# A change to a kernel

A Trainium2 kernel in raw Bass. Each change is traced through the code before it is run; then its result is given, and at the end why.

## The inputs

From the reference program:

~~~python
D_MODEL = 1024
BATCH = 1
SEQ = 512
DEPTH = 2
GRID_W = 64
CTX_LEN = 256
D_MIX = D_MODEL
D_RWKV = D_MIX // 4
RWKV_HEAD_DIM = 64
RWKV_HEADS = D_RWKV // RWKV_HEAD_DIM
DECAY_LORA = 64
ICL_LORA = 64
D_CONV = D_MIX // 4
CONV_WIDTH = 3
D_ATTN = D_MIX // 2
DIFF_HEAD_DIM = 64
DIFF_V_DIM = 2 * DIFF_HEAD_DIM
DIFF_HEADS = D_ATTN // DIFF_V_DIM
Q_BLOCK = 128
ROPE_THETA = 10000.0
ROPE_AXIS_DIM = DIFF_HEAD_DIM // 2
NORM_EPS = 1e-6
RWKV_GN_EPS = 64e-5
IN_SPLITS = (D_RWKV, D_RWKV, D_RWKV, DECAY_LORA, DECAY_LORA, ICL_LORA, ICL_LORA, D_RWKV,
             D_CONV, D_CONV, D_CONV, D_CONV,
             D_ATTN, D_ATTN, D_ATTN, D_ATTN)
D_IN = 4 * D_RWKV + 2 * DECAY_LORA + 2 * ICL_LORA + 4 * D_CONV + 4 * D_ATTN
CHUNK = 64
N_LEFT_CHUNKS = 8
BAND = (N_LEFT_CHUNKS + 1) * CHUNK
HEAD_DIM = 64
N_HEADS_A = 8
N_HEADS_B = 8
A_W = N_HEADS_A * HEAD_DIM
B_W = N_HEADS_B * HEAD_DIM
MIX_W = A_W + B_W
REL_CLIP = 256
LRU_WIDTH = D_MODEL
LRU_BLOCKS = 4
CONV_WIDTH_2 = 4
def setup_inputs(seed=0):
    out = dict(first_inputs(seed))
    for name, value in second_inputs(seed + 1).items():
        if name != "x":
            out[name + "_2"] = value
    return out
def setup_inputs(seed=0):
    import zlib
    import numpy as np
    out = dict(_drawn_inputs(seed))
    spreads = {}
    factors = {'rwkv_w_up': 5.761,
     'rwkv_ln_g': 3.906,
     'rwkv_ln_b': 30.235,
     'diff_subln_g': 2.734,
     'rg_b_a_2': 58.555,
     'rg_b_i_2': 27.394}
    for name, (base, spread) in spreads.items():
        noise = np.random.default_rng([zlib.crc32(name.encode()), seed]).standard_normal(out[name].shape)
        drawn = base * np.exp(spread * noise) if base else spread * noise
        out[name] = __import__('jax').numpy.asarray(drawn.astype(out[name].dtype))
    for name, factor in factors.items():
        out[name] = (out[name] * factor).astype(out[name].dtype)
    return out
~~~

## The kernel

This version passes the check below. Parts that the changes do not touch are left out, as marked.

~~~python
import itertools
import math
from contextlib import ExitStack
import numpy as np
import concourse.bass as bass
from concourse import mybir
ALU = mybir.AluOpType
ACT = mybir.ActivationFunctionType
AXX = mybir.AxisListType.X
F32 = mybir.dt.float32
F32R = mybir.dt.float32r
P = 128
D = 1024
NB = D // P
SEQ, CTX = 512, 256
TOK = SEQ + CTX
# ... lines 17 to 32 left out
    at, out = start, {}
# ... lines 34 to 39 left out
def constant_columns():
# ... lines 41 to 52 left out
    for d in range(2):
        before = t[:, None] < s[None, :] if d == 0 else t[:, None] > s[None, :]
# ... lines 55 to 76 left out
def build_program(nc, t, out):
    with ExitStack() as ctx:
# ... lines 79 to 88 left out
        hhi = place("hhi", [P, NB, TOK], F32R)
        hlo = place("hlo", [P, NB, TOK], F32R)
        wraw = place("wraw", [P, 2, 8, P])
        at_whi0, at_whi1 = here[0], here[0] + 8 * P * 4
        whi = place("whi", [P, 2, 8, P], F32R)
        at_wlo0, at_wlo1 = here[0], here[0] + 8 * P * 4
        wlo = place("wlo", [P, 2, 8, P], F32R)
        const = place("const", [P, NCONST])
        VC = place("VC", [P, 3, P])
# ... lines 98 to 119 left out
        ident, headones, ones, ident2, pick = cc("ident"), cc("headones"), cc("ones"), cc("ident2"), cc("pick")
        PW = [ctx.enter_context(nc.psum_tensor(f"PW{i}", [P, 1024], F32)) for i in range(4)]
        def bank(i):
            return PW[i // 2][:, (i % 2) * 512:(i % 2) * 512 + 512]
        sems = {}
        def S(name):
            if name not in sems:
                sems[name] = ctx.enter_context(nc.semaphore(name))
            return sems[name]
        totals = {}
        class Signal:
            def __init__(self, name, total):
                self.sem, self.base = S(name), totals.get(name, 0)
                totals[name] = self.base + total
            def at(self, n):
                return self.base + n
        SEGS = {TOK: [(0, 512), (512, TOK)], SEQ: [(0, 512)]}
        stages = []
# ... lines 138 to 178 left out
        def hi_part(act, i, st, u, desc):
            g = i * st["U"] + (st["g0"] + u)
            slot = u % 2
            act.wait_ge(S(f"w_landed{slot}"), (i * (st["U"] // 2) + (st["g0"] // 2 + u // 2)) * 16 + 16)
            wait_pos(act, S("w_used"), g - 1)
            kb = desc[2]
            act.activation(whi[:, slot, 0:kb, :], wraw[:, slot, 0:kb, :], ACT.Copy).then_inc(S("w_hi"), 1)
        def lo_part(dve, i, st, u, desc):
            g = i * st["U"] + (st["g0"] + u)
            slot = u % 2
            dve.wait_ge(S("w_hi"), g + 1)
            kb = desc[2]
            dve.tensor_tensor(wlo[:, slot, 0:kb, :], wraw[:, slot, 0:kb, :], whi[:, slot, 0:kb, :].bitcast(F32),
                              ALU.subtract).then_inc(S("w_split"), 1)
        def in_spare(st, i, u):
            return "spare" in st and isinstance(i, int) and i == 1 and u == 0
        def split_and_evac(eng, which, part, st):
            def do(i, last):
# ... lines 197 to 199 left out
                for u, desc in enumerate(st["body"]):
# ... lines 201 to 208 left out
                    if desc[7] and st["outs"][o][0] == which:
                        eng.wait_ge(S("w_used"), i * st["U"] + (st["g0"] + u + 1))
# ... lines 211 to 216 left out
                    if desc[7] and which == "dve" and "after" in st:
                        st["after"](eng, i, o)
# ... lines 219 to 238 stand in the diff
            def do(i, last):
                if "tail" in st and last:
                    st["tail"]["pe"](pe, st)
                    return
                if "ramp" in st and isinstance(i, int) and i == 0:
# ... lines 244 to 246 left out
                for u, (v, k0, kb, c0, cstep, o, first, fin) in enumerate(st["body"]):
# ... lines 248 to 254 left out
                    pe.wait_ge(S("w_split"), g + 1)
                    spare = in_spare(st, i, u)
                    wh, wl = st["spare"] if spare else (whi[:, u % 2], wlo[:, u % 2])
                    if first and not spare:
                        wait_pos(pe, S(f"evac_done{o % 2}"), i * (st["no"] // 2) + (st["o0"] // 2 + o // 2))
                    rhi, rlo = st["rhs"]
                    for s0, s1 in SEGS[st["ntok"]]:
                        acc = PW[o % 2][:, s0 + SEQ:s1 + SEQ] if spare else PW[o % 2][:, s0:s1]
                        for k in range(kb):
                            if "late" in st and isinstance(i, int) and i == 0 and (u, k) in st["late"]:
                                pe.wait_ge(*st["late"][u, k])
                            if "ready" in st and isinstance(i, int) and i == 0 and u == 0 and s0 == 0:
                                pe.wait_ge(*st["ready"](k))
                            a, b = first and k == 0, fin and k == kb - 1
                            pe.matmul(acc, wh[:, k, :], rhi[:, k0 + k, s0:s1], start=a, stop=False)
                            pe.matmul(acc, wl[:, k, :], rhi[:, k0 + k, s0:s1], start=False, stop=False)
                            last_mm = pe.matmul(acc, wh[:, k, :], rlo[:, k0 + k, s0:s1], start=False, stop=b)
                    last_mm.then_inc(S("w_used"), 1)
            run_turns(pe, st, do)
# ... lines 274 to 281 stand in the diff
                self.segs = []
                for i, u in enumerate(units):
                    for j, (s0, s1) in enumerate(u["segs"]):
                        self.segs.append((i, j, s0, s1, j == len(u["segs"]) - 1))
                n = len(self.segs)
                self.full = Signal("seg_full", sum(not s[4] for s in self.segs))
                self.free = [Signal(f"seg_free{b}", (n + 1 - b) // 2) for b in range(2)]
                self.full_before = [sum(not s[4] for s in self.segs[:i]) for i in range(n)]
                self.where = {(s[0], s[1]): i for i, s in enumerate(self.segs)}
            def chunks(self, u):
                return sum(u_["kb"] if s1 - s0 > 256 else u_["kb"] // 2 for u_ in [self.units[u]]
                           for s0, s1 in u_["segs"])
            def ks(self, i):
                u, j, s0, s1, last = self.segs[i]
# ... lines 296 to 308 stand in the diff
                for k in range(8):
                    e.wait_ge(*self.ready(k))
                    for i, (u, j, s0, s1, last) in enumerate(self.segs[:self.ramp]):
                        acc = bank(i)[:, 0:s1 - s0]
                        e.matmul(acc, whi[:, u, k, :], rhi[:, k, s0:s1], start=k == 0, stop=False)
                        e.matmul(acc, wlo[:, u, k, :], rhi[:, k, s0:s1], start=False, stop=False)
                        ins = e.matmul(acc, whi[:, u, k, :], rlo[:, k, s0:s1], start=False, stop=k == 7)
                        if k == 7 and last:
                            ins.then_inc(S("w_used"), 1)
                        elif k == 7:
                            ins.then_inc(self.full.sem, 1)
                    yield
                for _ in range(self.chunks(0) + self.chunks(1) - 8):
                    yield
# ... lines 323 to 327 left out
            def pe(self, e):
# ... lines 329 to 349 stand in the diff
                            else:
                                ins.then_inc(self.full.sem, 1)
                        yield
# ... lines 353 to 356 left out
            def evac(self, a, i):
                u, j, s0, s1, last = self.segs[i]
                if last:
                    a.wait_ge(S("w_used"), self.st["g0"] + u + 1)
                else:
                    a.wait_ge(self.full.sem, self.full.at(self.full_before[i] + 1))
                self.units[u]["evac"](a, s0, s1, bank(self.bank_of(i))[:, 0:s1 - s0]).then_inc(self.free[i % 2].sem, 1)
            def act(self, a):
                for i, (u, j, s0, s1, last) in enumerate(self.segs):
# ... lines 366 to 372 stand in the diff
                        yield
                self.evac(a, len(self.segs) - 1)
                yield
# ... lines 376 to 382 stand in the diff
                        yield
        def spin(e, i, count):
            for _ in range(count):
                e.matmul(bank(i)[:, 0:P], ones, ident, start=True, stop=True)
# ... lines 387 to 548 left out
        def dve_inputs(dve):
# ... lines 550 to 584 left out
            def low(b):
                dve.wait_ge(rooted.sem, rooted.at(b + 1))
                dve.tensor_tensor(hlo[:, b, :], htmp[:, b % 2, :], hhi[:, b, :].bitcast(F32), ALU.subtract) \
                   .then_inc(low_done.sem, 1)
# ... lines 589 to 635 left out
        def act_inputs(act):
# ... lines 637 to 662 left out
            def rounded(b):
# ... lines 664 to 705 left out
            a.drain()
            return a.activation(dst, work, ACT.Exp, scale=-0.5)
# ... lines 708 to 719 stand in the diff
            def add(eng, i, o):
                if isinstance(i, int) and i == st["iters"] - 1 and o == 1:
# ... lines 722 to 725 left out
                eng.drain().then_inc(added.sem, 1)
# ... lines 727 to 731 left out
                a.preload_act_table_set("natural_log_exp_and_others")
            def all_but_last(e):
# ... lines 734 to 741 stand in the diff
            return (arena(f"sq_{name}", [P, 2, TOK], off=o), arena(f"root_{name}", [P, TOK], off=o + 6 * K1),
                    arena(f"rstd_{name}", [P, TOK], off=o + 9 * K1), arena(f"tmp_{name}", [P, 2, TOK], off=o + 12 * K1))
        def post_norm(name, m, last, ntok, gcol):
            segs = SEGS[ntok]
            _, root, rstd, tmp = norm_buffers("post" + name)
            summed, rooted, xnew = (Signal(f"post_{n_}", c) for n_, c in (("summed", 1), ("rooted", 1), ("x", NB)))
            def act(a):
                a.wait_ge(summed.sem, summed.at(1))
                inverse_root(a, rstd[:, 0:ntok], root[:, 0:ntok], PW[2][:, 0:ntok], D, epsc[:, 0:1]) \
                    .then_inc(rooted.sem, 1)
            def pe(e):
                for s0, s1 in segs:
                    ins = e.matmul(PW[2][:, s0:s1], ones, last[:, s0:s1], start=False, stop=True)
                ins.then_inc(summed.sem, 1)
# ... lines 756 to 769 left out
            return dict(pe=pe, act=act, dve=dve, xnew=xnew)
        class Edge:
            CUT = ((0, SEQ), (SEQ, TOK))
# ... lines 773 to 785 stand in the diff
                def block(u, k, s0, s1):
                    acc = PW[u][:, s0:s1]
                    e.matmul(acc, whi[:, u, k, :], rhi[:, k, s0:s1], start=k == 0, stop=False)
                    e.matmul(acc, wlo[:, u, k, :], rhi[:, k, s0:s1], start=False, stop=False)
                    return e.matmul(acc, whi[:, u, k, :], rlo[:, k, s0:s1], start=False, stop=k == 7)
                for u in range(2):
                    e.wait_ge(S("w_split"), i * 2 + st["g0"] + u + 1)
# ... lines 793 to 795 left out
                    ins.then_inc(self.multiplied.sem, 1)
                lat, ctx = self.CUT
                e.wait_ge(added.sem, added.at(NB - 1))
                e.matmul(PW[2][:, lat[0]:lat[1]], ones, total[:, lat[0]:lat[1]], start=True, stop=False)
                for u in range(2):
# ... lines 801 to 804 left out
                    ins.then_inc(S("w_used"), 1)
# ... lines 806 to 821 stand in the diff
                    a.wait_ge(self.multiplied.sem, self.multiplied.at(u + 1))
                    a.wait_ge(added.sem, added.at(2 * i + u - 1))
                    out(u, 0)
                a.drain()
                self.act_root1(a, 0)
# ... lines 827 to 833 stand in the diff
                inverse_root(a, self.rstd[:, s0:s1], self.root[:, s0:s1], PW[2][:, s0:s1], D, epsc[:, 0:1]) \
                    .then_inc(self.rooted1.sem, 1)
            def dve_tail(self, v, st):
                i = st["iters"] - 1
# ... lines 838 to 844 stand in the diff
                add(0, added)
                self.lat = self.dve_branch(v, 0)
# ... lines 847 to 863 left out
            def act_square(self, a, s, b):
                s0, s1 = self.CUT[s]
                a.wait_ge(self.xnew.sem, self.xnew.at(NB * s + b + 1))
                if b >= 2:
                    a.wait_ge(self.summed.sem, self.summed.at(NB * s + b - 1))
                a.activation(self.sq[:, b % 2, s0:s1], xT[:, b, s0:s1], ACT.Square).then_inc(self.made.sem, 1)
            def pe_sum(self, e, s, b):
                s0, s1 = self.CUT[s]
                e.wait_ge(self.made.sem, self.made.at(NB * s + b + 1))
                e.matmul(PW[3][:, s0:s1], ones, self.sq[:, b % 2, s0:s1], start=b == 0, stop=b == NB - 1) \
                 .then_inc(self.summed.sem, 1)
# ... lines 875 to 887 left out
            def act_round(self, a, s, b):
                s0, s1 = self.CUT[s]
                a.wait_ge(self.scaled.sem, self.scaled.at(NB * s + b + 1))
                a.activation(hhi[:, b, s0:s1], self.tmp[:, b % 2, s0:s1], ACT.Identity, bias=self.shift(b, s)) \
                 .then_inc(self.rounded.sem, 1)
            def dve_low(self, v, s, b):
                s0, s1 = self.CUT[s]
                v.wait_ge(self.rounded.sem, self.rounded.at(NB * s + b + 1))
                v.scalar_tensor_tensor(out=hlo[:, b, s0:s1], in0=self.tmp[:, b % 2, s0:s1], scalar=self.shift(b, s),
# ... lines 897 to 914 stand in the diff
                lo_part(v, 0, st, 0, st["body"][0])
                lo_part(v, 0, st, 1, st["body"][1])
                for b in range(NB):
                    self.dve_scaled(v, 0, b)
# ... lines 919 to 924 stand in the diff
            ns = len(segs)
            sq, root, rstd, tmp = norm_buffers("pre" + name)
            made, summed, rooted, scaled, rounded, low_done = (
                Signal(f"pre_{n_}", c) for n_, c in (("squares", NB), ("summed", NB), ("rooted", 1),
                                                     ("scaled", NB), ("rounded", NB), ("low", NB)))
            def act(a):
                a.preload_act_table_set("natural_log_exp_and_others")
                for b in range(NB):
                    if xnew:
                        a.wait_ge(xnew.sem, xnew.at(b + 1))
                    if b >= 2:
                        a.wait_ge(summed.sem, summed.at(b - 1))
                    a.activation(sq[:, b % 2, 0:ntok], xT[:, b, 0:ntok], ACT.Square).then_inc(made.sem, 1)
                a.wait_ge(summed.sem, summed.at(NB))
# ... lines 939 to 945 left out
            def pe(e):
                for b in range(NB):
# ... lines 948 to 950 left out
                    ins.then_inc(summed.sem, 1)
                spin(e, 5, 20)
            def dve(v):
                def low(b):
                    v.wait_ge(rounded.sem, rounded.at(b + 1))
                    for s, (s0, s1) in enumerate(segs):
                        ins = v.scalar_tensor_tensor(out=to_lo[:, b, s0:s1], in0=tmp[:, b % 2, s0:s1], scalar=shift(b, s),
                                                     in1=to_hi[:, b, s0:s1].bitcast(F32), op0=ALU.add, op1=ALU.subtract)
                    ins.then_inc(low_done.sem, 1)
                v.wait_ge(rooted.sem, rooted.at(1))
                for b in range(NB):
# ... lines 962 to 967 left out
                    if b:
                        low(b - 1)
# ... lines 970 to 977 stand in the diff
                self.tmp = arena(f"branch_{name}", [P, 2, SEQ], off=65 * K1)
                (self.summed1, self.rooted1, self.xnew, self.squared, self.summed,
# ... lines 980 to 992 stand in the diff
                 .then_inc(self.summed.sem, 1)
# ... lines 994 to 1000 stand in the diff
                     .then_inc(self.rounded.sem, 1)
                    if b >= 4:
                        a.wait_ge(self.summed.sem, self.summed.at(b - 3))
                    a.activation(self.sq[:, b % 4, :], xT[:, b, 0:SEQ], ACT.Square).then_inc(self.squared.sem, 1)
                if "spare" in st:
                    a.wait_ge(S("w_landed0"), (st["g0"] // 2 + 1) * 16 + 16)
                    a.activation(st["spare"][0][:], wraw[:, 0], ACT.Copy).then_inc(S("w_hi"), 1)
# ... lines 1008 to 1017 stand in the diff
                                           in1=xT[:, b, 0:SEQ], op0=ALU.mult, op1=ALU.add).then_inc(self.xnew.sem, 1)
# ... lines 1019 to 1022 left out
                if "spare" in st:
                    v.wait_ge(S("w_hi"), st["g0"] + 3)
                    v.tensor_tensor(st["spare"][1][:], wraw[:, 0], st["spare"][0][:].bitcast(F32), ALU.subtract).then_inc(S("w_split"), 1)
                v.wait_ge(self.rooted.sem, self.rooted.at(1))
            def dve_low(self, v, b):
                v.wait_ge(self.rounded.sem, self.rounded.at(b + 1))
                v.scalar_tensor_tensor(out=self.into[1][:, b, 0:SEQ], in0=xT[:, b, 0:SEQ], scalar=self.gpre(b),
                                       in1=self.into[0][:, b, 0:SEQ].bitcast(F32), op0=ALU.mult, op1=ALU.subtract) \
                 .then_inc(self.low.sem, 1)
            def scale(self, v, dest, acc):
                return v.tensor_tensor(self.halves(dest), self.halves(acc), self.rstd, ALU.mult)
        def split_mix(ntok):
            hr, low_done = Signal("mix_rounded", NB), Signal("mix_low", NB)
            def act(a):
                for b in range(NB):
                    a.activation(hhi[:, b, 0:ntok], mix[:, b, 0:ntok], ACT.Copy).then_inc(hr.sem, 1)
            def dve(v):
                for b in range(NB):
                    v.wait_ge(hr.sem, hr.at(b + 1))
                    v.tensor_tensor(hlo[:, b, 0:ntok], mix[:, b, 0:ntok], hhi[:, b, 0:ntok].bitcast(F32),
                                    ALU.subtract).then_inc(low_done.sem, 1)
            return dict(act=act, dve=dve, ready=lambda k: (low_done.sem, low_done.at(k + 1)))
        def conv_mixer(l, full, before, late=None):
            n = TOK if full else SEQ
            cb = arena(f"cb{l}", [P, 8, TOK])
            edge = None if late else before[0]
            u = arena(f"cu{l}", [P, TOK], off=(24 if late else 66) * K1)
            y = arena(f"cy{l}", [P, TOK], off=(27 if late else 69) * K1)
            w = lambda j, hp: VC[:, l, LROW["conv_w"] + 2 * j + hp:LROW["conv_w"] + 2 * j + hp + 1]
            def put(j, func):
# ... lines 1053 to 1059 stand in the diff
            def dve_conv(v, hp):
                evacuated(v, 4 * hp)
# ... lines 1062 to 1179 left out
        def attention(l, full):
# ... lines 1181 to 1192 left out
            HS = 6 if full else 4
# ... lines 1194 to 1212 left out
            units = []
# ... lines 1214 to 1219 left out
            dense = Dense(f"attn{l}", units, (hhi, hlo))
# ... lines 1221 to 1269 left out
            def pe_values(e, h, is_ctx):
                f = final_of(h, is_ctx)
                last = HS * h + (5 if is_ctx else 3)
# ... lines 1273 to 1384 left out
            def chunks(m):
                nonlocal c
                for _ in range(m):
                    order.append(("unit", c, 0))
                    if c in at_chunk:
                        order.append(at_chunk[c])
                    c += 1
# ... lines 1392 to 1466 left out
        def rwkv(l, full, gates):
# ... lines 1468 to 2128 left out
            NG = len(groups)
# ... lines 2130 to 2132 left out
            rounded, low_done, y_done = Signal("mix_rounded", 6 + NG), Signal("mix_low", 4 + NG), Signal("readout_y", NG)
# ... lines 2134 to 2168 left out
            def pe_tail(e, st):
                rhi, rlo = st["rhs"]
# ... lines 2171 to 2290 left out
        before = []
        in_arena = lambda name, shape, off: arena(name, shape, off=48 * K1 + off)
        for l in range(DEPTH):
# ... lines 2294 to 2296 left out
            if l == 0:
                conv_mixer(l, full, [dict(sp=sp_inputs, pe=pe_inputs, act=act_inputs, dve=dve_inputs, ready=first_ready)],
                           late=True)
# ... lines 2300 to 2304 left out
            st, last, zero = squares_beside(f"{l}", m, in_arena,
                                             lambda ev: plain(f"wout{l}", t["w_out"][l], 0, 8, n, (hhi, hlo), ev))
            rwkv_part["zero"] = zero["dve"]
            if full:
                w = lambda kind, l=l + 1: (lambda b, s: scl[:, 3 * l + kind, 2 * b + s:2 * b + s + 1])
                edge = Edge(f"{l}", m, v(2), w(0), w(1))
# ... lines 2311 to 2313 left out
            if full:
                before = [edge]
        b2 = lambda name, base=0: (lambda b: VC[:, 2, B2ROW[name] + base + b:B2ROW[name] + base + b + 1])
        def attn2(m, last, gpost):
            TR, STEPS, HALF = 8, 32, 3
            w = kview(t["attn_w_in_2"][0])
            h2 = (arena2("h2hi", [P, NB, SEQ], F32R), arena2("h2lo", [P, NB, SEQ], F32R, off=16 * K1))
# ... lines 2321 to 2337 left out
            for tr in range(TR):
                for j in range(3):
# ... lines 2340 to 2342 left out
                    def ev(eng, i, o, acc, tr=tr, j=j):
# ... lines 2344 to 2346 left out
                            eng.wait_ge(sg["vturn"], tr - 1)
                        return ramp.scale(eng, (q, k, vch)[j][:, tr % 2, :], acc)
# ... lines 2349 to 2355 stand in the diff
            def evacuated(o):
                return S(f"evac_done{o % 2}"), o0 // 2 + o // 2 + 1
            def pe_units(e):
                for half, _ in enumerate(pe_ramp(e, st, ramp, (bank(0), bank(1)), h2, SEQ)):
# ... lines 2360 to 2362 left out
                for u, (v, k0, kb, c0, cstep, o, first, fin) in enumerate(body):
                    wh, wl = st["spare"] if u == 2 else (whi[:, u % 2], wlo[:, u % 2])
                    acc = unit_bank(u)
                    for kk in range(kb):
                        if u < 2:
                            continue
                        if kk == 0:
                            e.wait_ge(S("w_split"), g0 + u + 1)
# ... lines 2371 to 2637 left out
            def sp_units(sp):
                for u, (v, k0, kb, c0, cstep, o, first, fin) in enumerate(body):
# ... lines 2640 to 2644 left out
                    sp.wait_ge(S("w_split"), g0 + u - 1)
                    sp.dma_start(wraw[:, u % 2, 0:kb, :], v[:, k0:k0 + kb, c0:c0 + P]).then_inc(S(f"w_landed{u % 2}"), 16)
# ... lines 2647 to 2650 left out
            return mhi, mlo, dict(sp=sp_units, pool=pool_program, pe=pe_program, act=act_program, dve=dve_program), pe_begun
        def ffn(l, m, last, gpost):
            fhi = place(f"fhi{l}", [P, FB, SEQ], F32R, at=at_mix)
            flo = place(f"flo{l}", [P, FB, SEQ], F32R, at=at_mix + FB * SEQ * 4)
# ... lines 2655 to 2661 stand in the diff
            def ev_up(eng, i, o, acc):
                return ramp.scale(eng, gb[:, 1, :], acc)
            def act_silu(eng, i, o):
                if o == 0:
                    eng.wait_ge(S("evac_done0"), i + (st_gu["o0"] // 2 + 1))
                    eng.activation(gb[:, 0, :], gb[:, 0, :], ACT.Silu).then_inc(silu.sem, 1)
            def dve_gated(eng, i, o):
# ... lines 2669 to 2678 left out
                eng.tensor_tensor(lo, gb[:, 1, :], hi.bitcast(F32), ALU.subtract)
                eng.drain().then_inc(used.sem, 1)
# ... lines 2681 to 2686 stand in the diff
                pe_stage(e, st_gu)
            def act_program(a):
                ramp.act(a, st_gu)
                split_and_evac(a, "act", hi_part, st_gu)
# ... lines 2691 to 2700 left out
            st, last, zero = squares_beside(f"f{l}", m, in_arena2, lambda ev: add_stage(
                f"down{l}", body, NB // 2, SEQ, (fhi, flo), [("act", ev)] * 2))
            st["late"] = {(0, 0): (used.sem, used.at(FB - 1)), (2, 5): (used.sem, used.at(FB))}
            stream_phase(st, before=[gate_and_up, zero])
            return m, last
        def recurrent(m, last, gpost):
            w = kview(t["rg_w_in_2"][0])
            h2 = (arena2("h3hi", [P, NB, SEQ], F32R), arena2("h3lo", [P, NB, SEQ], F32R, off=16 * K1))
# ... lines 2709 to 2717 left out
            for u in range(16):
                body.append((w, 0, 8, 1024 + P * u if u < 8 else P * (u - 8), 0, u, True, True))
                def ev(eng, i, o, acc, u=u):
                    return ramp.scale(eng, xr[:, u, :] if u < 8 else gate[:, u - 8, :], acc)
# ... lines 2722 to 2728 stand in the diff
            def evacuated(o):
                return S(f"evac_done{o % 2}"), o0 // 2 + o // 2 + 1
            def pe_units(e):
                for half, _ in enumerate(pe_ramp(e, st, ramp, (bank(0), bank(1)), h2, SEQ)):
# ... lines 2733 to 2735 left out
                for u, (v, k0, kb, c0, cstep, o, first, fin) in enumerate(body):
                    wh, wl = st["spare"] if u == 2 else (whi[:, u % 2], wlo[:, u % 2])
                    acc = unit_bank(u)
                    for kk in range(kb):
                        if u < 2:
                            continue
                        if kk == 0:
                            e.wait_ge(S("w_split"), g0 + u + 1)
# ... lines 2744 to 2857 left out
            def pe_program(e):
                ramp.pe(e)
                dense = pe_units(e)
# ... lines 2861 to 2865 left out
            def act_program(a):
                ramp.act(a, st)
                dense = act_units(a)
# ... lines 2869 to 2881 left out
            def dve_program(v):
                ramp.dve(v, st)
                dense = dve_units(v)
# ... lines 2885 to 2911 left out
        st, last, zero = squares_beside("b20", m0, in_arena, lambda ev: plain("wout2", t["attn_w_out_2"][0], 0, 8, SEQ,
                                                                               mixed, ev))
        stream_phase(st, before=[attn_part, dict(zero, begun=attn_begun)])
        m, last = ffn(0, m0, last, b2("mix_post"))
        *mixed, rg_part, rg_ready = recurrent(m, last, b2("ffn_post"))
        m1 = arena("mo1", [P, NB, SEQ], off=24 * K1)
        st, last, zero = squares_beside("b21", m1, in_arena, lambda ev: plain("wout3", t["rg_w_out_2"][0], 0, 8, SEQ,
                                                                               mixed, ev))
        stream_phase(st, before=[rg_part, dict(zero, ready=rg_ready)])
        m, last = ffn(1, m1, last, b2("mix_post", 8))
# ... lines 2922 to 2924 left out
        _, lroot, lrstd, _ = norm_buffers("last")
# ... lines 2926 to 2975 left out
        def _(sp):
# ... lines 2977 to 2980 left out
        def _(pool):
# ... lines 2982 to 3007 left out
    _, table = constant_columns()
# ... lines 3009 to 3014 left out
~~~

## The check

Each version is built for the chip and then run in the instruction-level simulator with its race detector on. The run must end, and the outputs must be finite and agree with the reference within bounds. A version can fail by a data race, a semaphore race, a deadlock, NaN or inf, wrong values, a read of memory that it has not written, or a refusal by the build. The simulator fills memory that was never written with NaN and refuses most reads of bytes that still belong to an earlier tile. The race detector takes semaphore waits and drains, with what follows from them, as order. Queue order serves between TensorE's matmuls and transposes, except in the row-tile case below; on another engine it does not order a compute instruction's write after an earlier compute instruction's read, whatever the distance. It also counts as data races, when nothing orders them, two engines on one PSUM bank and 32-partition quadrant, reads included; two matmuls from different row tiles of one tiling mode into one bank and quadrant; and two Pool instructions in which different Q7 cores both read or both write the same 16 partitions, the cores being counted from each operand's start partition. A wait on an engine's compute instruction covers its earlier compute instructions. Most reads of SBUF or PSUM bytes last written under another tensor's name are refused, padding included.

## Change 1, to the kernel above

~~~diff
--- before.py
+++ after.py
@@ -219,20 +219,26 @@
                     if desc[7] and which == "act" and "after_act" in st:
                         st["after_act"](eng, i, o)
             run_turns(eng, st, do)
+            if which == "dve" and "after_dve" in st:
+                st["after_dve"](eng)
         def pe_ramp(pe, st, ramp, accs, rhs, n):
             pe.wait_ge(S("w_split"), st["g0"] + 2)
+            def low(k):
+                pe.wait_ge(ramp.low.sem, ramp.low.at(k + 1))
+                for u in range(2):
+                    ins = pe.matmul(accs[u], whi[:, u, k, :], rhs[1][:, k, 0:n], start=False, stop=k == 7)
+                    if k == 7:
+                        ins.then_inc(S("w_used"), 1)
             for k in range(8):
-                if k == 7:
-                    ramp.pe_sum(pe, 7)
-                pe.wait_ge(*ramp.ready(k))
+                pe.wait_ge(ramp.rounded.sem, ramp.rounded.at(k + 1))
                 for u in range(2):
                     pe.matmul(accs[u], whi[:, u, k, :], rhs[0][:, k, 0:n], start=k == 0, stop=False)
                     pe.matmul(accs[u], wlo[:, u, k, :], rhs[0][:, k, 0:n], start=False, stop=False)
-                    ins = pe.matmul(accs[u], whi[:, u, k, :], rhs[1][:, k, 0:n], start=False, stop=k == 7)
-                    if k == 7:
-                        ins.then_inc(S("w_used"), 1)
-                if k < 7:
-                    ramp.pe_sum(pe, k)
+                if k:
+                    low(k - 1)
+                ramp.pe_sum(pe, k)
+                if k == 7:
+                    low(7)
                 yield
             yield
         def pe_stage(pe, st):
@@ -274,8 +280,9 @@
             if "after_pe" in st:
                 st["after_pe"](pe)
         class Dense:
-            def __init__(self, name, units, rhs, ready=None, split_next=True):
+            def __init__(self, name, units, rhs, ready=None, split_next=True, first=None, spare=None):
                 self.units, self.rhs, self.ready, self.split_next = units, rhs, ready, split_next
+                self.first, self.spare = first, spare
                 self.ramp = sum(len(u["segs"]) for u in units[:2]) if ready else 0
                 self.body = [(u["w"], u["k0"], u["kb"], u["col"], 0, i, True, True) for i, u in enumerate(units)]
                 self.st = add_stage(name, self.body, 1, 0, rhs, [])
@@ -296,13 +303,34 @@
                 kb = self.units[u]["kb"]
                 return [(k,) for k in range(kb)] if s1 - s0 > 256 else [(k, k + 1) for k in range(0, kb, 2)]
             def bank_of(self, i):
-                return i if i < self.ramp else i % 2
+                return i if i < self.ramp or (self.spare and i == 2) else i % 2
             def freed(self, i):
                 b = i % 2
-                if i < self.ramp or i < 2:
+                if i < self.ramp or i < 2 or (self.spare and i == 2):
                     return ()
                 return ((self.free[b].sem, self.free[b].at(max(i // 2 - 1, 1) if i < self.ramp + 2 and self.ramp > 2
                                                            else i // 2)),)
+            def pe_two_parts(self, e):
+                rhi, rlo = self.rhs
+                def low(k):
+                    e.wait_ge(*self.ready(k))
+                    for u in range(2):
+                        ins = e.matmul(bank(u)[:, 0:SEQ], whi[:, u, k, :], rlo[:, k, 0:SEQ], start=False, stop=k == 7)
+                        if k == 7:
+                            ins.then_inc(S("w_used"), 1)
+                e.wait_ge(S("w_split"), self.st["g0"] + 2)
+                for k in range(8):
+                    e.wait_ge(*self.first(k))
+                    for u in range(2):
+                        e.matmul(bank(u)[:, 0:SEQ], whi[:, u, k, :], rhi[:, k, 0:SEQ], start=k == 0, stop=False)
+                        e.matmul(bank(u)[:, 0:SEQ], wlo[:, u, k, :], rhi[:, k, 0:SEQ], start=False, stop=False)
+                    if k:
+                        low(k - 1)
+                    if k == 7:
+                        low(7)
+                    yield
+                for _ in range(self.chunks(0) + self.chunks(1) - 8):
+                    yield
             def pe_ramp(self, e):
                 rhi, rlo = self.rhs
                 e.wait_ge(S("w_split"), self.st["g0"] + 2)
@@ -329,21 +357,22 @@
                 rhi, rlo = self.rhs
                 g0 = self.st["g0"]
                 if self.ready:
-                    yield from self.pe_ramp(e)
+                    yield from self.pe_two_parts(e) if self.first else self.pe_ramp(e)
                 for i, (u, j, s0, s1, last) in enumerate(self.segs):
                     if i < self.ramp:
                         continue
                     k0, kb = self.units[u]["k0"], self.units[u]["kb"]
-                    acc = bank(i % 2)[:, 0:s1 - s0]
+                    acc = bank(self.bank_of(i))[:, 0:s1 - s0]
+                    wh, wl = self.spare if self.spare and u == 2 else (whi[:, u % 2], wlo[:, u % 2])
                     if j == 0:
                         e.wait_ge(S("w_split"), g0 + u + 1)
                     for wait in self.freed(i):
                         e.wait_ge(*wait)
                     for ks in self.ks(i):
                         for k in ks:
-                            e.matmul(acc, whi[:, u % 2, k, :], rhi[:, k0 + k, s0:s1], start=k == 0, stop=False)
-                            e.matmul(acc, wlo[:, u % 2, k, :], rhi[:, k0 + k, s0:s1], start=False, stop=False)
-                            ins = e.matmul(acc, whi[:, u % 2, k, :], rlo[:, k0 + k, s0:s1], start=False, stop=k == kb - 1)
+                            e.matmul(acc, wh[:, k, :], rhi[:, k0 + k, s0:s1], start=k == 0, stop=False)
+                            e.matmul(acc, wl[:, k, :], rhi[:, k0 + k, s0:s1], start=False, stop=False)
+                            ins = e.matmul(acc, wh[:, k, :], rlo[:, k0 + k, s0:s1], start=False, stop=k == kb - 1)
                         if ks[-1] == kb - 1:
                             if last:
                                 ins.then_inc(S("w_used"), 1)
@@ -366,7 +395,7 @@
                     for c in range(len(self.ks(i))):
                         if c == 0 and i:
                             self.evac(a, i - 1)
-                        if c == 1 and j == 0 and not (self.ready and u == 0):
+                        if c == 1 and j == 0 and not (self.ready and u == 0) and not (self.spare and u == 1):
                             nxt = self.after(u)
                             if nxt is not None:
                                 hi_part(a, 0, self.st, u + 1, nxt)
@@ -376,7 +405,7 @@
             def dve(self, v):
                 for i, (u, j, s0, s1, last) in enumerate(self.segs):
                     for c in range(len(self.ks(i))):
-                        if c == 2 and j == 0 and not (self.ready and u == 0):
+                        if c == 2 and j == 0 and not (self.ready and u == 0) and not (self.spare and u == 1):
                             nxt = self.after(u)
                             if nxt is not None:
                                 lo_part(v, 0, self.st, u + 1, nxt)
@@ -708,12 +737,12 @@
         def squares_beside(name, m, place_at, make_stage):
             ring = place_at(f"msq_{name}", [P, 2, TOK], 0)
             total = place_at(f"msum_{name}", [P, TOK], 6 * K1)
-            added = Signal("squares_added", NB - 1)
+            added, squared = Signal("squares_added", NB - 1), Signal("squares_made", NB)
             def ev(eng, i, o, acc):
                 w = acc.shape[1]
                 if not isinstance(i, int) or i > 0:
                     eng.wait_ge(added.sem, i * 2 + (added.base + o - 1))
-                eng.activation(ring[:, o, 0:w], acc, ACT.Square)
+                eng.activation(ring[:, o, 0:w], acc, ACT.Square).then_inc(squared.sem, 1)
                 d = m[:, bass.ds(i * 2 + o, 1), 0:w].rearrange("p a n -> p (a n)")
                 return eng.activation(d, acc, ACT.Copy)
             st = make_stage(ev)
@@ -734,8 +763,12 @@
                 e.wait_ge(added.sem, added.at(NB - 1))
                 for s0, s1 in SEGS[st["ntok"]]:
                     e.matmul(PW[2][:, s0:s1], ones, total[:, s0:s1], start=True, stop=False)
+                if "summed" in st:
+                    e.wait_ge(squared.sem, squared.at(NB))
+                    e.matmul(PW[2][:, 0:SEQ], ones, ring[:, 1, 0:SEQ], start=False, stop=True).then_inc(st["summed"].sem, 1)
             st["after_pe"] = all_but_last
             st["squares"] = ring, total, added
+            st["squared"] = squared
             return st, ring[:, 1, :], dict(dve=zero, act=table)
         def norm_buffers(name):
             o = 48 * K1
@@ -773,13 +806,17 @@
             def __init__(self, name, m, gpost, gpre, shift):
                 self.m, self.gpost, self.gpre, self.shift = m, gpost, gpre, shift
                 self.sq, self.root, self.rstd, self.tmp = norm_buffers("edge" + name)
-                self.multiplied, self.edge_squared, self.ctx_added = (
-                    Signal("edge_multiplied", 2), Signal("edge_squared", 4), Signal("squares_added", 1))
+                self.spare = hhi[:, :, SEQ:SEQ + P], hlo[:, :, SEQ:SEQ + P]
+                self.multiplied, self.ctx_squared, self.ctx_added = (
+                    Signal("edge_multiplied", 2), Signal("squares_made", 2), Signal("squares_added", 1))
+                self.branch_squared = stages[-1]["squared"]
                 self.summed1, self.rooted1, self.xnew = (Signal(f"post_{n_}", c) for n_, c in (
                     ("summed", 2), ("rooted", 2), ("x", 2 * NB)))
                 self.made, self.summed, self.rooted, self.scaled, self.rounded, self.low = (
                     Signal(f"pre_{n_}", c) for n_, c in (("squares", 2 * NB), ("summed", 2 * NB), ("rooted", 2),
                                                          ("scaled", 2 * NB), ("rounded", 2 * NB), ("low", 2 * NB)))
+            def squares(self, n):
+                return self.branch_squared.sem, self.branch_squared.at(NB - 2 + n)
             def pe_tail(self, e, st):
                 i, (rhi, rlo) = st["iters"] - 1, st["rhs"]
                 ring, total, added = st["squares"]
@@ -806,16 +843,18 @@
                 e.wait_ge(self.ctx_added.sem, self.ctx_added.at(1))
                 e.matmul(PW[2][:, ctx[0]:ctx[1]], ones, total[:, ctx[0]:ctx[1]], start=True, stop=False)
                 self.pe_last(e, st, 1)
+                for b in range(2):
+                    self.pe_sum(e, 0, b)
             def pe_last(self, e, st, s):
                 s0, s1 = self.CUT[s]
-                e.wait_ge(self.edge_squared.sem, self.edge_squared.at(2 * s + 2))
+                e.wait_ge(*self.squares(2 * s + 2))
                 e.matmul(PW[2][:, s0:s1], ones, st["squares"][0][:, 1, s0:s1], start=False, stop=True).then_inc(self.summed1.sem, 1)
             def act_tail(self, a, st):
                 i = st["iters"] - 1
                 ring, total, added = st["squares"]
                 def out(u, s):
                     s0, s1 = self.CUT[s]
-                    a.activation(ring[:, u, s0:s1], PW[u][:, s0:s1], ACT.Square).then_inc(self.edge_squared.sem, 1)
+                    a.activation(ring[:, u, s0:s1], PW[u][:, s0:s1], ACT.Square).then_inc(self.branch_squared.sem, 1)
                     return a.activation(self.m[:, 2 * i + u, s0:s1], PW[u][:, s0:s1], ACT.Copy)
                 hi_part(a, i, st, 1, st["body"][1])
                 for u in range(2):
@@ -827,7 +866,10 @@
                 for u in range(2):
                     a.wait_ge(S("w_used"), 2 * i + st["g0"] + u + 1)
                     out(u, 1).then_inc(S(f"evac_done{u}"), 1)
+                    if u == 0:
+                        self.act_square(a, 0, 0)
                 hi_part(a, i, st, 2, st["next"])
+                self.act_square(a, 0, 1)
             def act_root1(self, a, s):
                 s0, s1 = self.CUT[s]
                 a.wait_ge(self.summed1.sem, self.summed1.at(s + 1))
@@ -838,7 +880,7 @@
                 ring, total, added = st["squares"]
                 def add(s, signal):
                     s0, s1 = self.CUT[s]
-                    v.wait_ge(self.edge_squared.sem, self.edge_squared.at(2 * s + 1))
+                    v.wait_ge(*self.squares(2 * s + 1))
                     v.tensor_tensor(total[:, s0:s1], total[:, s0:s1], ring[:, 0, s0:s1], ALU.add)
                     v.drain().then_inc(signal.sem, 1)
                 lo_part(v, i, st, 1, st["body"][1])
@@ -897,18 +939,22 @@
                                        in1=hhi[:, b, s0:s1].bitcast(F32), op0=ALU.add, op1=ALU.subtract).then_inc(self.low.sem, 1)
             def ready(self, k):
                 return self.low.sem, self.low.at(k + 1)
+            def first(self, k):
+                return self.rounded.sem, self.rounded.at(k + 1)
             def pe(self, e):
-                for b in range(NB):
+                for b in range(2, NB):
                     self.pe_sum(e, 0, b)
-                spin(e, 5, 20)
+                spin(e, 7, 20)
             def act(self, a, st):
                 hi_part(a, 0, st, 1, st["body"][1])
-                self.act_root1(a, 1)
-                for b in range(NB):
+                for b in range(2, NB):
                     self.act_square(a, 0, b)
                 self.act_root(a, 0)
                 for b in range(NB):
                     self.act_round(a, 0, b)
+                a.wait_ge(S("w_landed0"), (st["g0"] // 2 + 1) * 16 + 16)
+                a.activation(self.spare[0], wraw[:, 0], ACT.Copy).then_inc(S("w_hi"), 1)
+                self.act_root1(a, 1)
             def dve(self, v, st):
                 for _ in self.lat:
                     pass
@@ -919,6 +965,8 @@
                     if b:
                         self.dve_low(v, 0, b - 1)
                 self.dve_low(v, 0, NB - 1)
+                v.wait_ge(S("w_hi"), st["g0"] + 3)
+                v.tensor_tensor(self.spare[1], wraw[:, 0], self.spare[0].bitcast(F32), ALU.subtract).then_inc(S("w_split"), 1)
         def pre_norm(name, ntok, gcol, shift, xnew=None, into=None):
             segs = SEGS[ntok]
             to_hi, to_lo = into or (hhi, hlo)
@@ -970,8 +1018,9 @@
                 low(NB - 1)
             return dict(pe=pe, act=act, dve=dve, ready=lambda k: (low_done.sem, low_done.at(k + 1)))
         class Ramp:
-            def __init__(self, name, m, last, gpost, gpre, into):
-                self.m, self.last, self.gpost, self.gpre, self.into = m, last, gpost, gpre, into
+            def __init__(self, name, m, gpost, gpre, into):
+                self.m, self.gpost, self.gpre, self.into = m, gpost, gpre, into
+                self.previous = [s for s in stages if "squared" in s][-1]
                 spare = lambda j: xT[:, 2 * j:2 * j + 2, SEQ:TOK]
                 self.root1, self.rstd, self.work = spare(0), spare(1), spare(2)
                 self.sq = arena(f"sq_{name}", [P, 4, SEQ], off=57 * K1)
@@ -980,13 +1029,17 @@
                  self.rounded, self.low, self.rooted) = (Signal(n_, c) for n_, c in (
                      ("post_summed", 1), ("post_rooted", 1), ("post_x", NB), ("pre_squares", NB),
                      ("pre_summed", NB), ("pre_rounded", NB), ("pre_low", NB), ("pre_rooted", 1)))
-            def ready(self, k):
-                return self.low.sem, self.low.at(k + 1)
+            def begin(self, st):
+                def round_second(v):
+                    v.wait_ge(S("w_landed1"), (st["g0"] // 2) * 16 + 16)
+                    v.wait_ge(S("w_used"), st["g0"])
+                    v.tensor_copy(whi[:, 1], wraw[:, 1]).then_inc(S("w_hi"), 1)
+                self.previous["summed"] = self.summed1
+                self.previous["after_dve"] = round_second
             def halves(self, ap):
                 return ap.rearrange("p (a b) -> p a b", a=2)
             def pe(self, e):
-                e.matmul(PW[2][:, 0:SEQ], ones, self.last[:, 0:SEQ], start=False, stop=True).then_inc(self.summed1.sem, 1)
-                spin(e, 7, 24)
+                spin(e, 7, 17)
             def pe_sum(self, e, b):
                 e.wait_ge(self.squared.sem, self.squared.at(b + 1))
                 e.matmul(PW[3][:, 0:SEQ], ones, self.sq[:, b % 4, :], start=b == 0, stop=b == NB - 1) \
@@ -994,7 +1047,6 @@
             def act(self, a, st):
                 a.wait_ge(self.summed1.sem, self.summed1.at(1))
                 inverse_root(a, self.root1, self.work, self.halves(PW[2][:, 0:SEQ]), D, epsc[:, 0:1]).then_inc(self.rooted1.sem, 1)
-                hi_part(a, 0, st, 1, st["body"][1])
                 for b in range(NB):
                     a.wait_ge(self.xnew.sem, self.xnew.at(b + 1))
                     a.activation(self.into[0][:, b, 0:SEQ], xT[:, b, 0:SEQ], ACT.Identity, scale=self.gpre(b)) \
@@ -1008,10 +1060,9 @@
                 a.wait_ge(self.summed.sem, self.summed.at(NB))
                 inverse_root(a, self.rstd, self.work, self.halves(PW[3][:, 0:SEQ]), D, epsc[:, 0:1]).then_inc(self.rooted.sem, 1)
             def dve(self, v, st):
+                lo_part(v, 0, st, 1, st["body"][1])
                 v.wait_ge(self.rooted1.sem, self.rooted1.at(1))
                 for b in range(NB):
-                    if b == 1:
-                        lo_part(v, 0, st, 1, st["body"][1])
                     v.tensor_tensor(self.halves(self.tmp[:, b % 2, :]), self.halves(self.m[:, b, 0:SEQ]), self.root1, ALU.mult)
                     v.drain()
                     v.scalar_tensor_tensor(out=xT[:, b, 0:SEQ], in0=self.tmp[:, b % 2, :], scalar=self.gpost(b),
@@ -1053,7 +1104,8 @@
                 return lambda a, s0, s1, acc: a.activation(cb[:, j, s0:s1], acc, func)
             units = [dict(w=kview(t["w_in"][l]), k0=0, kb=8, col=C_CONV + P * j, segs=SEGS[n],
                           evac=put(j, ACT.Silu if j >= 6 else ACT.Copy)) for hp in range(2) for j in (2 + hp, 4 + hp, hp, 6 + hp)]
-            dense = Dense(f"conv{l}", units, (hhi, hlo), ready=before[-1]["ready"] if late else edge.ready)
+            dense = Dense(f"conv{l}", units, (hhi, hlo), ready=before[-1]["ready"] if late else edge.ready,
+                          **({} if late else dict(first=edge.first, spare=edge.spare)))
             def evacuated(v, i):
                 for j in range(len(units[i]["segs"])):
                     v.wait_ge(*dense.evacuated(i, j))
@@ -2349,7 +2401,8 @@
                     outs.append(("dve", ev))
             st = add_stage("qkv2", body, 1, SEQ, h2, outs)
             g0, o0, nu = st["g0"], st["o0"], st["U"]
-            ramp = Ramp("mix0", m, last, gpost, b2("mix_pre"), h2)
+            ramp = Ramp("mix0", m, gpost, b2("mix_pre"), h2)
+            ramp.begin(st)
             st["spare"] = [place(f"spare2_{x}", [P, 8, P], F32R, at=at_mix + 4 * K1 * i) for i, x in enumerate(("hi", "lo"))]
             def unit_bank(u):
                 return bank(7 if u == 2 else u % 2)
@@ -2655,7 +2708,7 @@
             assert at_mix + 2 * FB * SEQ * 4 <= nc.sbuf_usable_end
             gb = place(f"gb{l}", [P, 2, SEQ], at=at_mix + 2 * FB * SEQ * 4)
             wg, wu, wd = (kview(t[n_][l]) for n_ in ("ffn_w_gate_2", "ffn_w_up_2", "ffn_w_down_2"))
-            ramp = Ramp(f"ffn{l}", m, last, gpost, b2("ffn_pre", 8 * l), (hhi, hlo))
+            ramp = Ramp(f"ffn{l}", m, gpost, b2("ffn_pre", 8 * l), (hhi, hlo))
             silu, used = Signal("ffn_silu", FB), Signal("ffn_gated", FB)
             def ev_gate(eng, i, o, acc):
                 return ramp.scale(eng, gb[:, 0, :], acc)
@@ -2681,6 +2734,7 @@
             body = [(wg, 0, 8, 0, P, 0, True, True), (wu, 0, 8, 0, P, 1, True, True)]
             st_gu = add_stage(f"gateup{l}", body, FB, SEQ, (hhi, hlo), [("dve", ev_gate), ("dve", ev_up)])
             st_gu["ramp"], st_gu["after"], st_gu["after_act"] = ramp, dve_gated, act_silu
+            ramp.begin(st_gu)
             st_gu["spare"] = hhi[:, :, SEQ:SEQ + P], hlo[:, :, SEQ:SEQ + P]
             def pe_program(e):
                 ramp.pe(e)
@@ -2722,7 +2776,8 @@
                 outs.append(("dve", ev))
             st = add_stage("rgxg", body, 1, SEQ, h2, outs)
             g0, o0, nu = st["g0"], st["o0"], st["U"]
-            ramp = Ramp("mix1", m, last, gpost, b2("mix_pre", 8), h2)
+            ramp = Ramp("mix1", m, gpost, b2("mix_pre", 8), h2)
+            ramp.begin(st)
             st["spare"] = [place(f"spare3_{x}", [P, 8, P], F32R, at=at_mix + (16 + 4 * i) * K1) for i, x in enumerate(("hi", "lo"))]
             def unit_bank(u):
                 return bank(7 if u == 2 else u % 2)
~~~

### Trace

1. Hunks in order.
- `split_and_evac` runs `after_dve`. `pe_ramp` splits into hi work (waits `rounded`) and `low(k)`.
- `Dense` gains `first`, `spare`, `pe_two_parts`, bank 2 for segment 2, and skips the split at u == 1.
- `squares_beside` counts squares in `squares_made`, and its PE part may close the sum in PW[2].
- `Edge` spare is columns 512:640 of `hhi`/`hlo`. It uses `squares(n)`, moves two squares and sums into the tail, spins on bank 7, and runs `act_root1(a, 1)` last.
- `Ramp` drops `last` and `ready`. `begin` hangs `round_second` (DVE writes `whi[:, 1]`) and `summed1` on the previous stage.
- `conv_mixer`, `attn2`, `ffn` and `recurrent` call these.

2. Does the square count match? A plain stage has four iterations with two squares each: 8 increments, and PE waits `squared.at(NB)`, the eighth. In the edge stage, iterations 0 to 2 give 6. `out(0,0)` and `out(1,0)` give 7 and 8, and the context pair gives 9 and 10. `squares(n)` is `at(6 + n)`. `pe_last(0)` waits 8, `add(0)` 7, `add(1)` 9 and `pe_last(1)` 10. The second Signal reserves the extra 2, so the next base is 10 higher. All increments come from ScalarE in order, so the counts match.

3. Early sum. PE multiplies `ones` by `total` into PW[2] with start=True, then `ring[:, 1, 0:SEQ]` with stop=True after square 8. `Ramp.act` waits `summed1` before reading PW[2], and the old matmul in `Ramp.pe` is gone, so there is one increment. Does DVE read `m[:, 7]` before its Copy? The Copy precedes `inverse_root` on ScalarE, and DVE waits `rooted1`, which covers it.

4. `round_second` makes DVE a second incrementer of `w_hi`. With next-stage base g0, unit 0's hi part gives g0+1 on ScalarE. The old `Ramp.dve` split only unit 1, so unit 0's `lo_part`, waiting g0+1, belongs to the previous stage's loop, ahead of `after_dve`; its lines are left out. DVE then increments to g0+2, and `lo_part` of unit 1 waits g0+2. Could ScalarE's spare increment satisfy that wait instead? It sits after eight `xnew` waits, and DVE makes `xnew` only after `lo_part`. So that increment is ordered as g0+3, and no race remains.

5. Overwrite of `whi[:, 1]`. DVE itself read that slot in `lo_part` of unit g0-1, and DVE queue order does not cover write after read. The line `v.wait_ge(S("w_used"), st["g0"])` needs PE's unit g0-1, which waited `w_split` g0, the increment of that same read. PE's own reads are covered too. The landed value is `(g0//2)*16+16`, which `hi_part` gives for u = 1. The read-back waits g0+2, so the Vector same-engine hazard, which the Trainium skill says the DRAIN does not remove, is closed. Both operands are SBUF and 4-byte, and DVE already writes F32R in `wlo`.

6. `pe_ramp` order. At k = 0: hi terms, then `pe_sum(0)`. At k = 3: hi, `low(2)`, sum 3. At k = 7: hi, `low(6)`, sum 7, `low(7)`. ScalarE square b ≥ 4 waits `summed.at(b - 3)`; for b = 7 that is sum 3, made at k = 3. Sum 7 still precedes the wait on low 8, as before, so `rooted` cannot wait in a circle. Each bank starts once and stops at the last low term.

7. `pe_two_parts`, called only for l = 1, where n = SEQ: ramp = 2, banks 0 and 1. `first(k)` waits rounded k+1, `ready(k)` low k+1. DVE runs scaled(b), low(b-1), then low(7), so all are met. Yields are 8 plus 16-8 = 16, as in the old ramp. Bank 1 was PW[0]'s context half, read by `out(0, 1)` on ScalarE, and `rounded` comes later on that engine, so the bank is free.

8. Segment 2 on bank 2, PW[1][:, 0:512]. Its last printed reader, `out(1, 0)`, precedes `rounded`. Segment 3 uses bank 1 and waits `free[1].at(1)`, from segment 1. Segment 4 uses bank 0 and waits `free[0].at(2)`, segment 2's evacuation, which follows segment 0's. `evac` uses `bank_of(i)`, so reads match.

9. Split counts with the spare. Edge's ScalarE gives g0+2 by `hi_part`, then g0+3 from the spare. DVE waits g0+3 and raises `w_split` to g0+3. At u = 1 the split is skipped; at u = 2 unit 3 goes to slot 1, waiting `w_used` g0+2, so unit 1 is finished. The sequence has no gap.

10. Spare bytes. The old context columns were PE's operand in the tail; ScalarE waited both `w_used` values there before writing, and DVE follows by `w_hi`. The later hazard: `act_round(…, 1, b)` and `dve_low` rewrite columns 512:768 for context. Can that overtake unit 2's matmuls? A context round needs all context sums from PE, or may follow evacuation 2 on ScalarE. The interleaving lines in `conv_mixer` are left out. This stays a risk, not a finding.

11. Tail squares. `sq` starts at 48 K, the same bytes and layout as `ring`. Square 0 overwrites `ring[:, 0, 0:512]`, read by DVE's `add(0)`; its `xnew` wait is on a later DVE instruction. Square 1 overwrites `ring[:, 1, 0:512]`, read by `pe_last(0)`; `act_root1(a, 0)` waited `summed1`. Context columns 512:768 stay `ring`'s until PE has read them.

12. Tail deadlock? ScalarE waits xnew 1 after `out(0, 1)` and before `hi_part` of the next unit. DVE must advance `self.lat` twice before its `lo_part` of that unit. `self.lat` is created right after `add(0, added)`; its advances are left out. `add(1)` needs only square 9, already issued. PE sums 0 and 1 wait `made`, and need nothing later from PE. No printed line closes a cycle.

13. `act_root1(a, 1)` moved last. It reads bank 5 of PW[2], and the spin moved from bank 5 to 7, so they do not collide. `rooted1` still counts 1 then 2; latent work needs only 1. `root` and `rstd` context columns are disjoint from latent ones.

14. Weighing: every printed count, bank and overwrite closes. The riskiest new access is the spare in `hhi[:, :, SEQ:SEQ + P]` against the context rounding, followed by the tail's xnew wait; both depend partly on unseen interleaving. For DVE's `whi[:, 1]` write, the `w_used` wait closes it. The forecast is a pass; should it fail, a data race on the spare columns is the likeliest.

Verdict before the run: it passes the check (chance of passing: 79 in 100).

### Result

The version passed the check. It also gave the right result on a Trainium2 chip.

## Why change 1 passed

A near version failed with a data race:

~~~text
PsumBankConflict: PSUM bank conflict (core 0): Activation READ(PW2) and the earlier PE WRITE(PW2) both use PSUM bank 5, partitions 0-31, and nothing orders them: the earlier instruction is PE instruction #4342 and engine Activation is only synchronized with PE instructions through #4322.
Prior Instruction I-6172 :  PE Matmult out=[dt.float32@PW2_set+512:[[1024, 128], [1, 128]]] in=[dt.float32@const_55_set:[[3022, 128], [1, 128]], dt.float32@const_55_set+128:[[3022, 128], [1, 128]]] start_tensor_calc=True stop_tensor_calc=True tile_size=(128, 128) tile_position=(0, 0) 
[cut]
~~~

From that version to this one:

~~~diff
--- before.py
+++ after.py
@@ -945,5 +945,5 @@
                 for b in range(2, NB):
                     self.pe_sum(e, 0, b)
-                spin(e, 5, 20)
+                spin(e, 7, 20)
             def act(self, a, st):
                 hi_part(a, 0, st, 1, st["body"][1])
~~~

The fragile place is PSUM bank 5, the context half of `PW[2]`. `pe_last(e, st, 1)` finishes the context sum there, and `self.act_root1(a, 1)` reads it as `PW[2][:, s0:s1]` with columns 512 to 767.

Before the change, ScalarE did that read ahead of every square in `act`. `Edge.pe` ran `pe_sum` for all eight squares before `spin(e, 5, 20)`, and `pe_sum` waits on `made`. The waits therefore put the spin after the read.

The change moves the read behind the squares, the rounding and the spare split. The last `made` wait no longer covers it, so nothing orders a spin in bank 5 before or after it. `spin(e, 7, 20)` puts the throwaway matmuls in `PW[3][:, 512:640]` instead.

The near version differs only in that argument. Its message names an Activation READ of PW2 against a PE matmul at `PW2_set+512`, 128 columns wide, with both inputs from the const table: `ones` and `ident`, as `spin` issues. The Activation side is not printed as an instruction; it is likely `act_root1(a, 1)`.

The bank-and-quadrant rule comes from the check and the message, and the Trainium skill's PSUM page agrees. Those matmuls also use `start=True` on columns 512 to 639, part of the finished sum, so on that order the values would be overwritten too (not run on a chip).

The trace in hindsight. The forecast was right, and step 13 holds the deciding fact: the root reads bank 5 and the spin moved to bank 7. It does not say why the old order was safe (the `made` waits), nor check who else uses bank 7.

Step 14 claims more than the trace had shown in "every printed count, bank and overwrite closes": step 10 left the spare columns against context rounding open. Its "likeliest" failure, a race on those columns, is not what the near version showed; the fault there was in bank 5.

Steps 4, 10 and 12 rested partly on left-out lines. The pass settles for the simulated program that the spare columns do not race and that the tail does not deadlock; the chip run gave the right result. The counts in steps 2, 5, 7, 8 and 9 recompute correctly.

To carry over. When a PSUM read is moved later on its engine, list the PE writes to that bank, warm-up matmuls included, that were ordered after it only through waits on that engine's following instructions.
